# A change to a kernel

A Trainium2 kernel in raw Bass for eight cores. Each change is traced through the code before it is run; then its result is given, and at the end why.

## The inputs

From the reference program:

~~~python
D_MODEL = 1024
BATCH = 8
SEQ = 4096
DEPTH = 4
N_MIXERS = 2
ROPE_THETA = 10000.0
NORM_EPS = 1e-6
A_HEADS = 16
A_HEAD_DIM = 64
A_WIDTH = A_HEADS * A_HEAD_DIM
A_GROUPS = ((128, 1), (512, 4), (2048, 16))
A_N_GROUPS = len(A_GROUPS)
A_QKV_COLS = A_N_GROUPS * 3 * A_WIDTH
A_IN_COLS = A_QKV_COLS + A_WIDTH
B_HEADS = 16
B_KV_HEADS = 4
B_HEAD_DIM = 64
B_WIDTH = B_HEADS * B_HEAD_DIM
B_KV_WIDTH = B_KV_HEADS * B_HEAD_DIM
IDX_HEADS = 8
IDX_DIM = 64
TOPK_MAX = 256
Q_BLOCK = 128
B_SPLITS = (B_WIDTH, B_KV_WIDTH, B_KV_WIDTH, IDX_HEADS * IDX_DIM, IDX_DIM, IDX_HEADS, B_WIDTH)
B_IN_COLS = sum(B_SPLITS)
N_A_LAYERS = (DEPTH + 1) // 2
N_B_LAYERS = DEPTH // 2
def setup_inputs(seed: int = 0) -> dict:
    key = jax.random.key(seed)
    ks = jax.random.split(key, 12)
    f32 = jnp.float32
    x = jax.random.normal(ks[0], (BATCH, SEQ, D_MODEL), f32)
    c = jax.random.normal(ks[1], (BATCH, D_MODEL), f32)
    offset = jax.random.randint(ks[2], (BATCH, 1), 0, 4096, dtype=jnp.int32)
    positions = (offset + jnp.arange(SEQ, dtype=jnp.int32)[None, :]).astype(jnp.int32)
    norm_g = 1.0 + 0.02 * jax.random.normal(ks[3], (DEPTH, D_MODEL), f32)
    ada_w = 0.02 * jax.random.normal(ks[4], (DEPTH, D_MODEL, 3 * D_MODEL), f32)
    ada_b = 0.02 * jax.random.normal(ks[5], (DEPTH, 3 * D_MODEL), f32)
    a_w_in = jax.random.normal(ks[6], (N_A_LAYERS, D_MODEL, A_IN_COLS), f32) * (D_MODEL ** -0.5)
    a_w_out = jax.random.normal(ks[7], (N_A_LAYERS, A_WIDTH, D_MODEL), f32) * (A_WIDTH ** -0.5)
    b_w_in = jax.random.normal(ks[8], (N_B_LAYERS, D_MODEL, B_IN_COLS), f32) * (D_MODEL ** -0.5)
    b_w_out = jax.random.normal(ks[9], (N_B_LAYERS, B_WIDTH, D_MODEL), f32) * (B_WIDTH ** -0.5)
    final_g = 1.0 + 0.02 * jax.random.normal(ks[10], (D_MODEL,), f32)
    return {'x': x, 'c': c, 'positions': positions, 'norm_g': norm_g, 'ada_w': ada_w,
            'ada_b': ada_b, 'a_w_in': a_w_in, 'a_w_out': a_w_out, 'b_w_in': b_w_in,
            'b_w_out': b_w_out, 'final_g': final_g}
~~~

## The kernel

This version passes the check below. Parts that the changes do not touch are left out, as marked.

~~~python
import numpy as np
import ml_dtypes
import concourse.bass as bass
import concourse.mybir as mybir
from concourse.bass_utils import run_bass_kernel_spmd
from contextlib import ExitStack
F32 = mybir.dt.float32
BF16 = mybir.dt.bfloat16
I32 = mybir.dt.int32
U8 = mybir.dt.uint8
ALU = mybir.AluOpType
AF = mybir.ActivationFunctionType
AX = mybir.AxisListType.X
S = 4096
# ... lines 15 to 71 left out
    for hp in range(8):
# ... lines 73 to 114 left out
class Mem:
    def __init__(self, sb, off, end):
        self.sb, self.off, self.end = sb, off, end
    def get(self, n, dt):
        size = n * ESZ[dt]
        v = self.sb[:, self.off // 2:(self.off + size) // 2]
        self.off += (size + 255) // 256 * 256
        assert self.off <= self.end, (self.off, self.end)
        return v if dt == BF16 else v.bitcast(dt)
    def ring(self, count, n, dt):
        return [self.get(n, dt) for _ in range(count)]
class Waits:
    def __init__(self, e, sem, at):
        self.e, self.sem, self.at, self.seen = e, sem, at, {}
    def wait_ge(self, name, key):
        v = self.at[name][key]
        if self.seen.get(name, 0) < v:
            self.seen[name] = v
            self.e.wait_ge(self.sem[name], v)
# ... lines 134 to 145 left out
NRP = 3
COMPUTE = ("ci", "x", "sw", "v", "gt", "S", "P", "bS", "bP", "bex", "wi", "is", "o", "tr", "md",
           "qb", "ve", "ex", "th", "ndc", "sq", "sqr", "uta", "rl", "ca", "wtk", "tbs", "aca",
# ... lines 149 to 155 stand in the diff
def merged(a, b):
    ta, tb = sum(w for w, _ in a) or 1.0, sum(w for w, _ in b) or 1.0
    i = j = 0
    ca = cb = 0.0
    out = []
    while i < len(a) or j < len(b):
# ... lines 162 to 170 left out
class Prog:
# ... lines 172 to 174 left out
        self.at = {n: {} for n in COMPUTE + DMAS}
# ... lines 176 to 178 left out
    def mark(self, name, key, times=1):
        assert key not in self.at[name], (name, key)
        self.top[name] += times * (16 if name in DMAS else 1)
        self.at[name][key] = self.top[name]
        self.newest[name] = key
    def sg(self, name, key, times=1):
        by = 16 if name in DMAS else 1
        self.made[name] += by * times
        assert self.made[name] == self.at[name][key], (name, key, self.made[name], self.at[name][key])
        return self.sem[name], by
    def last(self, *names):
        return [(n, self.newest[n]) for n in names if n in self.newest]
    def build(self):
# ... lines 192 to 195 left out
        self.pos = dt("pos", [1, S], I32, kind="ExternalInput").ap()
# ... lines 197 to 201 left out
        self.awin = dt("awin", [2, 8, 10, 128, 8, 128], F32, kind="ExternalInput").ap()
# ... lines 203 to 207 left out
        self.out = dt("out", [S, D], F32, kind="ExternalOutput").ap()
        self.yTd = dt("yT_scr", [D, S], BF16, kind="Internal").ap()
        self.gbd = dt("gb_scr", [4, 128, D], F32, kind="Internal").ap()
        self.QTd = dt("QT_scr", [32, 128, 8, 128], BF16, kind="Internal").ap()
        self.QiTd = dt("QiT_scr", [8, 128, 4, 512], BF16, kind="Internal").ap()
        self.GTd = dt("GT_scr", [32, 64, 16, 128], BF16, kind="Internal").ap()
# ... lines 214 to 219 stand in the diff
            self.cb = es.enter_context(nc.sbuf_tensor("cbs", [128, CB_N], BF16))
            self.cf = es.enter_context(nc.sbuf_tensor("cfs", [128, CF_N], F32))
            self.sm = es.enter_context(nc.sbuf_tensor("small", [128, 512], F32))
# ... lines 223 to 227 left out
            self.sem = {n: es.enter_context(nc.semaphore(f"s_{n}")) for n in COMPUTE + DMAS if self.top[n]}
            block = es.enter_context(nc.Block())
            @block.tensor
            def _(e):
                self.tensor_program(e, Waits(e, self.sem, self.at))
            @block.scalar
            def _(e):
                self.scalar_program(e, Waits(e, self.sem, self.at))
            @block.vector
            def _(e):
                self.vector_program(e, Waits(e, self.sem, self.at))
            @block.gpsimd
            def _(e):
                self.gpsimd_program(e, Waits(e, self.sem, self.at))
            @block.sync
            def _(e):
                self.sync_program(e, Waits(e, self.sem, self.at))
# ... lines 245 to 247 left out
    def psb(self, bank, n=1):
        return self.ps[:, bank * 512:(bank + n) * 512]
    def lay_out(self):
        SB = self.SB
        self.UT = Mem(SB, UT_OFF, TAB_OFF).get(32768, BF16)
        self.UT3 = self.UT.rearrange("p (k t) -> p k t", k=8)
        self.TAB = Mem(SB, TAB_OFF, REG_OFF).get(8192, BF16)
        m = Mem(SB, REG_OFF, SIDE_OFF)
# ... lines 256 to 262 stand in the diff
        m = Mem(SB, SIDE_OFF, SIDE_END)
        self.b_yq = m.get(1024, BF16)
        self.b_dc = m.get(16, F32)
        m = Mem(SB, SIDE_END, REG_END)
        self.qb = m.ring(2, 512, BF16)
        m.get(1024, BF16)
        self.o_fg = Mem(SB, m.off, REG_END).get(1024, F32)
        self.t1 = m.ring(NRP, 512, F32)
# ... lines 271 to 282 left out
        q0, k0, v0 = m.get(4096, BF16), m.get(4096, BF16), m.get(4096, BF16)
        q1, k1, v1 = m.get(4096, BF16), m.get(4096, BF16), m.get(4096, BF16)
        self.a_QT, self.a_KT, self.a_V = [q0, q1], [k0, k1], [v0, v1]
        self.a_nd = m.get(8192, F32)
        self.a_PT = m.ring(3, 1024, BF16)
        self.a_yb = m.ring(2, 512, BF16)
# ... lines 289 to 314 left out
        self.b_qi = m.get(2048, BF16)
        self.b_rl = m.ring(3, 1024, F32)
        m = Mem(SB, TAB_OFF + 4 * K1, REG_OFF)
        self.b_junk0 = (m.get(4096, U8), m.get(4096, BF16))
        m = Mem(SB, REG_OFF, SIDE_OFF)
        self.b_junk1 = (m.get(4096, U8), m.get(4096, BF16))
    def plan_all(self):
# ... lines 322 to 328 stand in the diff
        self.xjoin = []
        self.join = []
# ... lines 331 to 347 left out
    def pp(self):
        self.npp += 1
        return (self.npp - 1) % 4
# ... lines 351 to 353 left out
    def piece(self, kind, ap):
        k = len(self.pieces)
        slot = sum(p["kind"] == "in" for p in self.pieces) % NWB
        self.pieces.append(dict(k=k, kind=kind, ap=ap, slot=slot, end=None))
        return k
    def place_pieces(self):
# ... lines 360 to 362 left out
        for i, st in enumerate(self.steps):
# ... lines 364 to 393 left out
        order = {"C": 0, "L": 1}
        for i, st in enumerate(self.steps):
# ... lines 396 to 411 left out
    def add(self, k, **kw):
        kw["k"] = k
        self.steps.append(kw)
        return kw
# ... lines 416 to 476 left out
        self.join = self.last("ld", "md", "xh", "sq", "tr", "uta", "utd", "gbs")
# ... lines 478 to 500 left out
    def st_x(self, l, piece, tc, dst):
# ... lines 502 to 504 left out
        st = dict(k="X", l=l, piece=piece, tc=tc, bank=b, free=list(self.bank[b]), i=i, tab=list(self.tab) + self.xjoin)
# ... lines 506 to 509 left out
        self.bank[b] = [("t2", i)]
        self.pieces[piece]["end"] = ("x", i)
        b2 = self.pp()
        nx = dict(k="R", i=i, tc=tc, dst=dst, bank=b2)
        return st, nx
    def st_r(self, nx):
# ... lines 516 to 521 left out
        if nx["dst"][0] == "ob":
            self.plan_ob(nx, 1)
        return nx
    def plan_ob(self, st, times):
        slot = self.nob % 2
        st["o"], st["oslot"], st["oprev"] = self.nob, slot, self.obn[slot]
        self.nob += 1
        self.mark(f"ob{slot}", st["o"], times)
# ... lines 530 to 536 stand in the diff
        def emit_proj(s):
            kind, u, tc = s
            hp, g = order[u]
            first = u < 2
            if kind == "V":
                if tc == 0:
                    s_piece[0] = self.piece("in", self.awin[la, hp, 3 * g + 2])
# ... lines 544 to 558 left out
            st = self.add("AX", l=l, u=u0 + u, g=g, tp=tp, half=half, j=j, piece=s_piece[0], kind=kind, bank=b[0],
                          free=list(self.bank[b[half]]), tab=self.tab + self.xjoin)
# ... lines 561 to 575 left out
            if tp == 3:
                pend.append(dict(k="AL", u=u0 + u, qk="QK".index(kind), last=[(f"xs{i % 3}", i) for i in (j - 2, j - 1, j)],
                                 join=self.join0 if first else []))
        def flush():
            while pend:
                st = pend.pop(0)
                if st["k"] == "AL":
                    self.mark(f"aq{st['u'] % 2}", (st["u"], st["qk"]), 4)
                self.steps.append(st)
# ... lines 585 to 591 stand in the diff
            d = DIL[g]
            nb = 32 // d
            U = u0 + u
            if kind == "S":
                self.add("S", l=l, u=U, s=j, g=g, free=list(self.bank[4] + self.bank[5]),
                         join=self.join0 if u == 0 else [])
# ... lines 598 to 602 left out
                if n >= 3:
                    self.aprev[U, j] = (u0 + (n - 3) // 16, min((n - 3) % 16 + 1, 15))
                self.bank[4] = [("ex", (U, j))]
                self.bank[5] = []
                return
            self.add("P", l=l, u=U, s=j, g=g, free=list(self.bank[6] + self.bank[7]))
# ... lines 609 to 638 stand in the diff
        def att_steps(u):
            out = []
            for s in range(17):
                if s < 16:
                    out.append((1.0, ("S", u, s)))
# ... lines 644 to 649 left out
        for u in range(24):
            nxt = proj_steps(u + 1) if u + 1 < 24 else self.wob_steps(l, [("S", (u0 + 22, 15))] + self.last("ad", "xs0", "xs1", "xs2"))
            for s in merged(att_steps(u), nxt):
                if s[0] in ("S", "P"):
                    emit_att(s)
                elif s[0] == "W":
# ... lines 656 to 664 stand in the diff
        return [(1.0, ("W", l, kc)) for kc in range(8)]
    def emit_w(self, s):
        _, l, kc = s
        w = self.awout if l % 2 == 0 else self.bwout
        p = self.piece("out", w[l // 2].rearrange("(k p) n -> p k n", p=128)[:, kc, :])
# ... lines 670 to 682 left out
    def plan_out(self, l, src, nxt, order, ahead=0):
# ... lines 684 to 688 left out
        for q in range(9):
            if q < 8:
                tc = order[q]
                for t4 in range(4):
# ... lines 693 to 698 left out
                    free = []
# ... lines 700 to 729 left out
        self.join = self.last("o", "tr", "ha", "sq", "xh", "uta", "utd", "wob", "hs0", "hs1", "hs2", "hs3", "hs4", "hs5", "hs6", "hs7")
# ... lines 731 to 734 left out
    def plan_b(self, l, src, last):
        lb = l // 2
        bw = self.bwin[lb]
        self.join0 = self.join
# ... lines 739 to 744 left out
        def rope(pc, dst):
            k = self.piece("in", bw[pc])
            for tc in range(8):
                st, nx = self.st_x(l, k, tc, dst)
# ... lines 749 to 766 left out
        self.bank[b] = [("wtk", l)]
        self.pieces[k]["end"] = ("wi", l)
        return self.plan_batt(l, bw, src, last)
    def plan_batt(self, l, bw, src, last):
# ... lines 771 to 792 left out
        def tick():
            clock[0] += 1
            while fin and fin[0][0] <= clock[0]:
                step_d(*fin.pop(0)[2])
# ... lines 797 to 846 left out
        def emit_bg(s):
# ... lines 848 to 852 left out
            elif kind == "I":
                _, n, t, c0, h = s
# ... lines 855 to 857 left out
                b, free = pair()
                key = (l, n, t, h, c0)
                self.add("I", l=l, n=n, t=t, h=h, c=c0, cw=cw, i=i, bank=b, free=free, rfree=relu[i % 3], key=key,
                         prev=ia_prev.get((t, c0)) if h else None,
# ... lines 862 to 910 left out
        def emit_s(i):
# ... lines 912 to 915 left out
            b, free = pair()
# ... lines 917 to 1004 left out
        order = list(range(7, -1, -1))
# ... lines 1006 to 1009 left out
        self.join = self.last("bS", "bP", "is", "bex", "rl", "ca", "aca", "ia", "u", "mk", "acd", "rc", "y6", "g5",
                              "d1", "d3", "yq", "ql0", "ql1", "qil")
# ... lines 1012 to 1014 left out
    def tensor_program(self, e, w):
        for st in self.steps:
# ... lines 1017 to 1024 left out
                self.pe_v(e, w, st)
            elif k == "S":
                self.pe_a_scores(e, w, st)
# ... lines 1028 to 1034 stand in the diff
                self.pe_transposes(e, w, st)
            elif k == "O":
                self.pe_out(e, w, st)
# ... lines 1038 to 1050 left out
        for name, key in events:
# ... lines 1052 to 1056 left out
    def pe_chunk(self, e, w, st, name, key, tc=None):
        tc = st["tc"] if tc is None else tc
        w3 = self.wbuf(st["piece"])
        w.wait_ge("cast", st["piece"])
        w.wait_ge("uta", (st["l"], tc, 5))
        w.wait_ge("utd", (st["l"], tc, 7))
        for name_, key_ in st["free"]:
            w.wait_ge(name_, key_)
        for kc in range(8):
            mm = e.matmul(self.psb(st["bank"]), lhsT=w3[:, kc, :], rhs=self.UT3[:, kc, tc * 512:(tc + 1) * 512],
                          start=(kc == 0), stop=(kc == 7))
        mm.then_inc(*self.sg(name, key))
# ... lines 1069 to 1071 left out
        bank = self.psb(st["bank"] + half)
# ... lines 1073 to 1076 left out
        for name, key in st["free"]:
# ... lines 1078 to 1088 left out
        for name, key in st["free"]:
            w.wait_ge(name, key)
        e.matmul(self.psb(st["bank"]), lhsT=self.cb[:, CB_SWAP:CB_SWAP + 128], rhs=self.qb[i % 2], start=True,
                 stop=True).then_inc(*self.sg("sw", i))
# ... lines 1093 to 1101 left out
        for name, key in st["free"]:
# ... lines 1103 to 1107 left out
                mm = e.matmul(self.psb(st["bank"])[:, jj * 128:(jj + 1) * 128],
                              lhsT=UTd[:, kc, r_, b_ * 128:(b_ + 1) * 128], rhs=w3[:, kc, :],
                              start=(kc == 0), stop=(kc == 7))
# ... lines 1111 to 1121 left out
        for name, key in st["free"]:
# ... lines 1123 to 1139 left out
        for name, key in st["free"]:
# ... lines 1141 to 1167 left out
        for name, key in st["free"]:
            w.wait_ge(name, key)
        for kc in range(8):
            mm = e.matmul(self.psb(st["bank"]), lhsT=cbc[:, kc, :], rhs=ws[:, kc, :], start=(kc == 0), stop=(kc == 7))
# ... lines 1172 to 1208 left out
        for name, key in st["free"]:
# ... lines 1210 to 1213 left out
                mm = e.matmul(self.psb(st["bank"])[:, jj * 128:(jj + 1) * 128],
                              lhsT=self.UT3[:, kc, J * 128:(J + 1) * 128], rhs=w3[:, kc, :],
                              start=(kc == 0), stop=(kc == 7))
# ... lines 1217 to 1220 left out
        for name, key in st["free"]:
# ... lines 1222 to 1224 left out
                mm = e.matmul(self.psb(st["bank"])[:, J * 8:(J + 1) * 8], lhsT=self.UT3[:, kc, J * 128:(J + 1) * 128],
                              rhs=w3[:, kc, 0:8], start=(kc == 0), stop=(kc == 7))
# ... lines 1227 to 1232 left out
        for name, key in st["free"]:
            w.wait_ge(name, key)
        for c1 in range(0, cw, 512):
            cn = min(512, cw - c1)
            mm = e.matmul(self.psb(st["bank"] + c1 // 512)[:, 0:cn], lhsT=Qi3[p0:p0 + 64, h // 2, t * 128:(t + 1) * 128],
                          rhs=self.b_Ki[p0:p0 + 64, c + c1:c + c1 + cn], start=True, stop=True)
# ... lines 1239 to 1244 left out
        for name, key in st["free"]:
            w.wait_ge(name, key)
        for e_ in range(2):
            e.matmul(self.psb(sl + e_), lhsT=self.b_KT[64 * e_:64 * e_ + 64, p * 4096 + j * 128:p * 4096 + (j + 1) * 128],
                     rhs=qb[64 * e_:64 * e_ + 64, p * 512:(p + 1) * 512], start=True, stop=False)
        for e_ in range(2):
# ... lines 1251 to 1253 left out
    def pe_b_pv(self, e, w, st):
# ... lines 1255 to 1257 left out
        w.wait_ge("ve", (st["l"], 1, 7))
        for name, key in st["free"]:
            w.wait_ge(name, key)
        for e_ in range(2):
# ... lines 1262 to 1264 left out
    def scalar_program(self, e, w):
        for st in self.steps:
            k = st["k"]
            if k == "consts":
                w.wait_ge("c0", 0)
                e.activation(out=self.sm[:, 384:392], in_=self.sm[:, 392:400], func=AF.Silu).then_inc(*self.sg("ci", 0))
            elif k == "tb":
                self.act_table(e, w, st)
            elif k == "X":
# ... lines 1274 to 1277 left out
                e.activation(out=self.qb[i % 2], in_=self.psb(st["bank"]), func=AF.Copy).then_inc(*self.sg("qb", i))
            elif k == "V":
# ... lines 1280 to 1282 left out
                if u >= 2:
                    w.wait_ge("P", (u - 2, 15))
                e.activation(out=self.a_V[u % 2][:, J0 * 128:(J0 + 4) * 128], in_=self.psb(st["bank"]),
# ... lines 1286 to 1298 stand in the diff
                self.act_norm(e, w, st)
            elif k == "N2":
                self.act_ut(e, w, st)
            elif k == "BV":
# ... lines 1303 to 1306 left out
                e.activation(out=self.b_V4[:, J0:J0 + 4, 2 * p:2 * p + 2, 0:64],
                             in_=self.psb(st["bank"]).rearrange("p (j e c) -> p j e c", j=4, e=2),
                             func=AF.Copy).then_inc(*self.sg("ve", (l, p, J0 // 4)))
            elif k == "WI":
                w.wait_ge("wi", st["l"])
                e.activation(out=self.wtok[:, :], in_=self.psb(st["bank"])[:, 0:256], func=AF.Copy,
                             scale=IDX_SCALE).then_inc(*self.sg("wtk", st["l"]))
            elif k == "BG":
                key = (st["l"], st["p"], st["tc"])
                w.wait_ge("gt", key)
# ... lines 1317 to 1341 left out
        which = st["which"]
# ... lines 1343 to 1345 left out
    def act_a_exp(self, e, w, st):
# ... lines 1347 to 1350 left out
        w.wait_ge("S", (u, s))
        if self.aprev.get((u, s)) is not None:
            w.wait_ge("P", self.aprev[u, s])
        P3 = self.a_PT[self.aslot[u, s]].rearrange("p (e q) -> p e q", e=2)
# ... lines 1355 to 1371 stand in the diff
        sm = self.sm
        self.wait_all(w, st.get("join", []))
        for i in range(4):
# ... lines 1375 to 1385 left out
            e.activation(out=self.norm_xh(tag, g, i), in_=self.norm_h(tag, g, i), func=AF.Square,
                         accum_out=sm[:, tt:tt + 1]).then_inc(*self.sg("sq", (tag, g, i)))
# ... lines 1388 to 1390 left out
    def act_ut(self, e, w, st):
        tag, g, l, tc = st["tag"], st["g"], st["l"], st["tc"]
        self.wait_all(w, st.get("join", []))
# ... lines 1394 to 1406 left out
        for name, key in st["rfree"]:
            w.wait_ge(name, key)
        e.activation(out=self.b_rl[i % 3][:, 0:cw], in_=self.psb(st["bank"], 2)[:, 0:cw],
                     func=AF.Relu).then_inc(*self.sg("rl", (l, i)))
# ... lines 1411 to 1426 left out
        l, n, it, t = st["l"], st["n"], st["it"], st["t"]
# ... lines 1428 to 1440 left out
    def vector_program(self, e, w):
        for st in self.steps:
# ... lines 1443 to 1451 left out
            elif k == "X":
                i = st["i"]
                c0 = st["tc"] * 512
                w.wait_ge("x", i)
                w.wait_ge("qb", i)
                if i >= NRP:
                    w.wait_ge("ad", i - NRP)
                self.wait_all(w, st["tab"])
                e.tensor_tensor(out=self.t2[i % NRP], in0=self.psb(st["bank"]), in1=self.TAB[:, c0:c0 + 512],
                                op=ALU.mult).then_inc(*self.sg("t2", i))
            elif k == "AX" and st["half"]:
                self.dve_rope(e, w, st)
            elif k == "R":
                i = st["i"]
                c0 = 4096 + st["tc"] * 512
                w.wait_ge("sw", i)
                if i >= NRP:
                    w.wait_ge("ad", i - NRP)
                e.tensor_tensor(out=self.t1[i % NRP], in0=self.psb(st["bank"]), in1=self.TAB[:, c0:c0 + 512],
                                op=ALU.mult).then_inc(*self.sg("t1", i))
            elif k == "S":
                self.dve_band(e, w, st)
            elif k == "E":
# ... lines 1475 to 1480 stand in the diff
                self.dve_residual(e, w, st)
            elif k == "N1":
# ... lines 1483 to 1499 left out
            elif k == "MK":
# ... lines 1501 to 1503 left out
                self.wait_all(w, st["prev"])
                e.tensor_scalar(out=self.b_mk[t][:, 0:ncols], in0=self.b_sc[t][:, 0:ncols],
                                scalar1=self.bs[:, 8 + t:9 + t], scalar2=NEG_BIG, op0=ALU.is_le,
                                op1=ALU.mult).then_inc(*self.sg("mk", (l, n, t)))
# ... lines 1508 to 1518 left out
    def dve_rope(self, e, w, st):
        j, tp = st["j"], st["tp"]
        po = self.psb(st["bank"], 2).rearrange("p (w i) -> p w i", w=2)
# ... lines 1522 to 1525 left out
        for name, ring, c0 in (("t2", self.a_tc, tp * 512), ("t1", self.a_ts, 2048 + tp * 512)):
# ... lines 1527 to 1541 left out
        which = st["which"]
# ... lines 1543 to 1584 left out
    def dve_mod(self, e, w, st):
        j, l, cc = st["j"], st["l"], st["cc"]
        pp = self.psb(st["bank"])
# ... lines 1588 to 1595 left out
        c0 = 192 + l * 24 + cc * 4
        w.wait_ge("ld", (j, "t"))
        e.tensor_reduce(out=self.sm[:, c0:c0 + 4], in_=tmp, axis=AX, op=ALU.add).then_inc(*self.sg("ld", (j, "r")))
        if cc >= 4:
            h0 = (cc - 4) * 512
            w.wait_ge("abb", l)
            n = self.layers.index(l)
            if cc == 4 and n:
                w.wait_ge("gbs", self.layers[n - 1])
            e.tensor_tensor(out=self.i_gbt[:, h0:h0 + 512], in0=pp, in1=self.i_abb[:, h0:h0 + 512],
                            op=ALU.add).then_inc(*self.sg("ld", (j, "g")))
    def dve_mod_end(self, e, w, st):
        l, sm = st["l"], self.sm
        m0 = 192 + l * 24
        w.wait_ge("c1", 0)
        w.wait_ge("c2", 0)
# ... lines 1612 to 1615 left out
        e.scalar_tensor_tensor(out=sm[:, 96 + l * 8:104 + l * 8], in0=sm[:, m0 + 8:m0 + 16], scalar=1.0,
                               in1=sm[:, 160 + l * 8:168 + l * 8], op0=ALU.add,
                               op1=ALU.mult).then_inc(*self.sg("ld", (l, "b")))
        e.tensor_copy(out=sm[:, 128 + l * 8:136 + l * 8],
                      in_=sm[:, m0:m0 + 8]).then_inc(*self.sg("ld", (l, "c")))
    def dve_band(self, e, w, st):
# ... lines 1622 to 1624 left out
        w.wait_ge("ex", (u, s))
        e.tensor_tensor(out=P3, in0=P3,
                        in1=self.cb[:, CB_BAND:CB_BAND + cols].unsqueeze(1).to_broadcast([128, 2, cols]),
                        op=ALU.mult).then_inc(*self.sg("bm", (u, s)))
    def dve_a_evict(self, e, w, st):
        u, G, g = st["u"], st["G"], st["g"]
# ... lines 1631 to 1662 stand in the diff
        w.wait_ge("gb", st["l"])
        w.wait_ge(f"wl{k % NST}", k)
        e.tensor_tensor(out=self.o_wob[:, kc * 1024:(kc + 1) * 1024], in0=self.wst[k % NST], in1=self.o_gb,
                        op=ALU.mult).then_inc(*self.sg("wob", k))
# ... lines 1667 to 1677 left out
    def dve_rstd(self, e, w, st):
        tag, g, sm = st["tag"], st["g"], self.sm
# ... lines 1680 to 1684 left out
        e.reciprocal(out=sm[:, 32 + 4 * g:36 + 4 * g], in_=ms).then_inc(*self.sg("nc", (tag, g, "r")))
    def dve_ut(self, e, w, st):
        tag, g, l, tc = st["tag"], st["g"], st["l"], st["tc"]
        self.wait_all(w, st.get("join", []))
# ... lines 1689 to 1738 left out
    def dve_bis_init(self, e, w, st):
# ... lines 1740 to 1742 left out
        cs = slice(t0, 4)
# ... lines 1744 to 1777 left out
        l, n, it, t = st["l"], st["n"], st["it"], st["t"]
# ... lines 1779 to 1786 left out
    def dve_update(self, e, w, st):
        l, n, it = st["l"], st["n"], st["it"]
        bs = self.bs
        st0, st1 = 32 + 4 * it, 36 + 4 * it
        if st["k"] == "UD":
            a, b, tag = 2 if n == 0 else 0, 2 if n == 7 else 3, "d"
            w.wait_ge("u", (l, n, "c", it, b - 1))
            e.scalar_tensor_tensor(out=bs[:, 20 + a:20 + b], in0=bs[:, 16 + a:16 + b], scalar=TOPK - 0.5,
                                   in1=bs[:, st0 + a:st0 + b], op0=ALU.is_gt,
                                   op1=ALU.mult).then_inc(*self.sg("u", (l, n, "ind", it, tag)))
# ... lines 1797 to 1811 left out
    def gpsimd_program(self, e, w):
        for st in self.steps:
# ... lines 1814 to 1816 left out
            elif k == "R":
                self.pool_rope(e, w, st)
# ... lines 1819 to 1829 stand in the diff
                e.memset(self.b_V, 1.0).then_inc(*self.sg("vms", st["l"]))
            elif k == "d5":
                w.wait_ge("d4r", st["key"])
                w.wait_ge("d4g", st["key"])
                e.tensor_tensor(out=self.b_rd[0:64, :], in0=self.b_rd[0:64, :], in1=self.b_gq[0:64, :],
                                op=ALU.mult).then_inc(*self.sg("g5", st["key"]))
    def pool_cast(self, e, w, st):
# ... lines 1837 to 1842 left out
        if p["prev"] is not None:
            w.wait_ge(*p["prev"])
        b = self.wgt if p["kind"] == "gate" else self.wbf[p["slot"]]
        e.tensor_copy(out=b, in_=self.wst[k % NST]).then_inc(*self.sg("cast", k))
    def pool_rope(self, e, w, st):
        i, tc, dst = st["i"], st["tc"], st["dst"]
        t1, t2 = self.t1[i % NRP], self.t2[i % NRP]
        w.wait_ge("t2", i)
        w.wait_ge("t1", i)
# ... lines 1852 to 1859 left out
        e.tensor_tensor(out=out, in0=t1, in1=t2, op=ALU.add).then_inc(*self.sg("ad", i))
# ... lines 1861 to 1870 left out
    def sync_program(self, e, w):
        for st in self.steps:
# ... lines 1873 to 1885 left out
            elif k == "tabst":
                w.wait_ge("tbs", "cos")
                e.dma_start(out=self.TABd[:, :], in_=self.TAB).then_inc(*self.sg("tabst", 0))
            elif k == "G":
                y, G = st["y"], st["G"]
                w.wait_ge("yb", y)
                e.dma_start(out=self.yTd[st["hp"] * 128:(st["hp"] + 1) * 128, G * 512:(G + 1) * 512],
                            in_=self.a_yb[y % 2]).then_inc(*self.sg(f"yo{y % 2}", y))
            elif k == "GB":
                l = st["l"]
                self.wait_all(w, st["join"])
                w.wait_ge("gbs", l)
                e.dma_start(out=self.o_gb, in_=self.gbd[l]).then_inc(*self.sg("gb", l))
            elif k == "FG":
                self.wait_all(w, st["join"])
                e.dma_start(out=self.o_fg, in_=self.fg.partition_broadcast(128)).then_inc(*self.sg("fg", st["l"]))
# ... lines 1902 to 1910 left out
            elif k == "F":
                for i in range(4):
                    l, n, tt = st["l"], 4 * st["g"] + i, 4 * st["tc"] + i
                    w.wait_ge("fin", n)
                    e.dma_start(out=self.out[tt * 128:(tt + 1) * 128, :],
# ... lines 1916 to 1921 stand in the diff
                self.dma_heads_load(e, w, st)
            elif k == "tabla":
# ... lines 1924 to 1928 left out
            elif k == "QI":
                self.wait_all(w, st["prev"])
                e.dma_start(out=self.b_qi, in_=self.QiTd[st["n"]].rearrange("p a q -> p (a q)")
                            ).then_inc(*self.sg("qil", (st["l"], st["n"])))
            elif k == "LQ":
                sq = st["sq"]
                self.wait_all(w, st["prev"])
# ... lines 1936 to 1939 left out
            elif k == "tabld":
                self.wait_all(w, st["join"])
                w.wait_ge("tabst", 0)
                e.dma_start(out=self.TAB, in_=self.TABd[:, :]).then_inc(*self.sg("tabld", st["l"]))
        for i in range(8):
            w.wait_ge(f"hs{i}", self.newest[f"hs{i}"])
    def dma_consts(self, e):
        e.dma_start(out=self.sm[:, 392:400], in_=self.cT[:, :]).then_inc(*self.sg("c0", 0))
        e.dma_start(out=self.cf[:, :], in_=self.cfd[:, :]).then_inc(*self.sg("k1", 0))
        e.dma_start(out=self.cb[:, :], in_=self.cbd[:, :]).then_inc(*self.sg("k0", 0))
        e.dma_start(out=self.sm[:, 288:384], in_=self.adabT[:, :]).then_inc(*self.sg("c1", 0))
# ... lines 1951 to 2002 left out
        _, which, a = st["dst"]
# ... lines 2004 to 2009 left out
    def dma_halves_store(self, e, w, st):
# ... lines 2011 to 2013 left out
        sem, by = self.sg(f"xs{j % 3}", j, 2)
        for s_ in range(2):
            w.wait_ge("ad", ("a", j, s_))
            e.dma_start(out=self.QKd[u % 2, st["qk"], s_, tp], in_=self.a_st[j % 3][:, 512 * s_:512 * s_ + 512]
                        ).then_inc(sem, by)
    def dma_heads_load(self, e, w, st):
# ... lines 2020 to 2022 left out
        self.wait_all(w, st["last"])
        if u >= 2:
            w.wait_ge("S", (u - 2, 15))
        sem, by = self.sg(f"aq{u % 2}", (u, qk), 4)
        for e_ in range(2):
            for s_ in range(2):
                p0 = 64 * e_ + 32 * s_
                e.dma_start(out=buf[p0:p0 + 32, :].rearrange("d (t c) -> d t c", t=8),
                            in_=self.QKd[u % 2, qk, s_].rearrange("p (t e d) c -> e d (p t) c", t=2, e=2)[e_]
                            ).then_inc(sem, by)
    def dma_table_a(self, e, w, st):
        self.wait_all(w, st["join"])
        w.wait_ge("tabst", 0)
        sem, by = self.sg("tabla", st["l"], 4)
        for t in range(2):
            for which in range(2):
# ... lines 2039 to 2044 stand in the diff
        sem, by = self.sg(f"ob{st['oslot']}", o, 2)
        for e_ in range(2):
            e.dma_start(out=self.GTd[4 * tc:4 * tc + 4, :, 2 * p + e_, :].rearrange("b d q -> d b q"),
                        in_=self.b_ob[st["oslot"]][64 * e_:64 * e_ + 64, :].rearrange("p (b q) -> p b q", b=4)
                        ).then_inc(sem, by)
# ... lines 2050 to 2114 left out
~~~

## The check

Each version is built for the chip and then run in the instruction-level simulator with its race detector on. The run must end, and the outputs must be finite and agree with the reference within bounds. A version can fail by a data race, a semaphore race, a deadlock, NaN or inf, wrong values, a read of memory that it has not written, or a refusal by the build. The simulator fills memory that was never written with NaN and refuses most reads of bytes that still belong to an earlier tile.

## Change 1, to the kernel above

~~~diff
--- before.py
+++ after.py
@@ -149,7 +149,7 @@
            "t2", "t1", "bm", "ev", "rcp", "nm", "wob", "ha", "nc", "xh", "utd", "ia", "u", "mk", "acd", "rc", "y6",
            "sg", "ld", "tb", "fin",
            "cast", "ad", "yb", "g5", "vms")
-DMAS = ("wl0", "wl1", "k0", "k1", "c0", "c1", "c2", "pos", "xs0", "xs1", "xs2", "aq0", "aq1", "tabla", "ad0", "ad1", "abb", "gbs", "tabst", "tabld",
+DMAS = ("wl0", "wl1", "k0", "k1", "c0", "c1", "c2", "pos", "xs0", "xs1", "xs2", "aq0", "aq1", "tabla", "n1", "n2", "n3", "q0", "q1", "q2", "q3", "ad0", "ad1", "abb", "gbs", "tabst", "tabld",
         "xl0", "xl1", "xl2", "xl3", "xl4", "xl5", "yo0", "yo1", "hl0", "hl1", "hl2", "hl3",
         "hs0", "hs1", "hs2", "hs3", "hs4", "hs5", "hs6", "hs7", "yl0", "yl1", "gb", "fg",
         "ob0", "ob1", "ql0", "ql1", "qil", "d1", "d2", "d3", "d4r", "d4g", "yq")
@@ -214,6 +214,8 @@
         self.TABd = dt("TAB_scr", [128, 8192], BF16, kind="Internal").ap()
         self.QKd = dt("QK_scr", [2, 2, 2, 4, 128, 512], BF16, kind="Internal").ap()
         self.dend = dt("den_scr", [32, 2048], F32, kind="Internal").ap()
+        self.adend = dt("aden_scr", [2, 4096], F32, kind="Internal").ap()
+        self.ardend = dt("arden_scr", [2, 4096], F32, kind="Internal").ap()
         self.rdend = dt("rden_scr", [32, 2048], F32, kind="Internal").ap()
         with ExitStack() as es:
             self.SB = es.enter_context(nc.sbuf_tensor("SB", [128, SB_BYTES // 2], BF16))
@@ -256,7 +258,7 @@
         self.wst = m.ring(NST, 1024, F32)
         self.wbf = m.ring(NWB, 1024, BF16)
         m = Mem(SB, SIDE_OFF, SIDE_END)
-        self.a_th, self.a_sg = m.get(512, F32), m.get(512, F32)
+        self.a_th = m.get(512, F32)
         m = Mem(SB, SIDE_OFF, SIDE_END)
         self.b_th = m.get(512, F32)
         self.b_ob = m.ring(2, 512, BF16)
@@ -322,7 +324,8 @@
         self.steps = []
         self.pieces = []
         self.bank = [[] for _ in range(8)]
-        self.nx = self.npp = self.nrope = self.nyo = self.nu = self.nob = 0
+        self.yb_at = {}
+        self.nh = self.nx = self.npp = self.nrope = self.nyo = self.nu = self.nob = 0
         self.obn = [None, None]
         self.hs_at = {}
         self.adlast, self.aslot, self.aprev, self.nm0, self.wob_last = {}, {}, {}, {}, {}
@@ -530,7 +533,7 @@
         self.obn[slot] = (f"ob{slot}", st["o"])
     def plan_a(self, l):
         la = l // 2
-        order = [(hp, g) for hp in range(8) for g in (2, 1, 0)]
+        order = [(hp, g) for hp in range(8) for g in (0, 1, 2)]
         u0 = self.nu
         self.nu += 24
         pend = []
@@ -585,7 +588,45 @@
         s_piece = [None]
         g_piece = [None]
         banks = []
+        nstep = [0]
+        h0 = self.nh
+        self.nh += 8
+        chain = []
         self.join0 = self.join
+        def step_n(k, h, u):
+            self.add("A" + k, l=l, h=h, u=u)
+            if k == "n1":
+                self.mark("n1", h, 2)
+            elif k == "n2":
+                self.mark("n2", h)
+            elif k == "n3":
+                self.mark("rcp", h)
+                self.mark("n3", h)
+            else:
+                for q in range(4):
+                    self.mark(f"q{q}", h, 2)
+        def tick():
+            if chain:
+                step_n(*chain.pop(0))
+        def gate(hp, G):
+            if G == 0:
+                while chain:
+                    tick()
+                g_piece[0] = self.piece("gate", self.awin[la, hp, 9])
+            b = self.pp()
+            y = self.nyo
+            self.nyo += 1
+            h = h0 + hp
+            self.add("G", l=l, u=h, h=h, G=G, hp=hp, piece=g_piece[0], bank=b, free=list(self.bank[b]), y=y)
+            self.mark("gt", (h, G))
+            self.mark("th", (h, G))
+            self.mark("nm", (h, G, 0))
+            self.mark("nm", (h, G, 1))
+            self.mark("yb", y)
+            self.yb_at[h, G] = y
+            self.mark(f"yo{y % 2}", y)
+            self.bank[b] = [("nm", (h, G, 0))]
+            self.pieces[g_piece[0]]["end"] = ("gt", (h, G))
         def emit_att(s):
             kind, u, j = s
             hp, g = order[u]
@@ -609,30 +650,18 @@
             self.mark("P", (U, j))
             if j % 2 == 1:
                 G = j // 2
-                self.add("E", l=l, u=U, G=G, g=g, join=(self.join0 if u == 0 else []) + self.last("yb"))
+                prev = [("yb", self.yb_at[h0 + hp - 1, G])] if g == 0 and hp else []
+                self.add("E", l=l, u=U, G=G, g=g, join=(self.join0 if u == 0 else []) + prev)
                 self.mark("ev", (U, G))
                 self.bank[6] = [("ev", (U, G))]
                 self.bank[7] = []
-                if g == 2:
+                if g == 0:
                     self.mark("ndc", (U, G))
                     self.bank[7] = [("ndc", (U, G))]
-                if g == 0:
-                    if G == 0:
-                        g_piece[0] = self.piece("gate", self.awin[la, hp, 9])
-                    b = self.pp()
-                    y = self.nyo
-                    self.nyo += 1
-                    self.add("G", l=l, u=U, G=G, hp=hp, piece=g_piece[0], bank=b, free=list(self.bank[b]), y=y)
-                    self.mark("gt", (U, G))
-                    self.mark("th", (U, G))
-                    self.mark("rcp", (U, G))
-                    self.mark("nm", (U, G, 0))
-                    self.nm0[y] = (U, G, 0)
-                    self.mark("nm", (U, G, 1))
-                    self.mark("yb", y)
-                    self.mark(f"yo{y % 2}", y)
-                    self.bank[b] = [("nm", (U, G, 0))]
-                    self.pieces[g_piece[0]]["end"] = ("gt", (U, G))
+                if g == 2 and G == 7:
+                    chain.extend((k, h0 + hp, U) for k in ("n1", "n2", "n3", "n4"))
+            elif g == 0 and hp:
+                gate(hp - 1, j // 2)
         def proj_steps(u):
             return [(2.4, ("Q", u, t)) for t in range(8)] + [(2.4, ("K", u, t)) for t in range(8)] + \
                 [(2.2, ("V", u, t)) for t in range(8)]
@@ -656,9 +685,14 @@
                     self.emit_w(s)
                 else:
                     emit_proj(s)
+                nstep[0] += 1
+                if nstep[0] % 2 == 0:
+                    tick()
             flush()
+        for G in range(8):
+            gate(7, G)
         self.y_done = {tc: [(f"yo{y % 2}", y) for y in (self.nyo - 8 + tc, self.nyo - 9 + tc)] for tc in range(8)}
-        self.join = self.last("x", "S", "P", "gt", "ex", "ve", "th", "ndc", "bm", "ev", "nm", "ad", "yb", "yo0", "yo1", "xs0", "xs1", "xs2", "t1")
+        self.join = self.last("x", "S", "P", "gt", "ex", "ve", "n1", "n2", "n3", "q0", "q1", "q2", "q3", "rcp", "th", "ndc", "bm", "ev", "nm", "ad", "yb", "yo0", "yo1", "xs0", "xs1", "xs2", "t1")
         self.join_y = self.join
     def wob_steps(self, l, join):
         self.wob_join = join
@@ -1028,7 +1062,7 @@
             elif k == "P":
                 self.pe_a_pv(e, w, st)
             elif k == "G":
-                self.pe_chunk(e, w, st, "gt", (st["u"], st["G"]), tc=st["G"])
+                self.pe_chunk(e, w, st, "gt", (st["h"], st["G"]), tc=st["G"])
             elif k == "M":
                 self.pe_mod(e, w, st)
             elif k == "N2":
@@ -1286,13 +1320,13 @@
                              func=AF.Copy).then_inc(*self.sg("ve", (u, J0 // 4)))
             elif k == "S":
                 self.act_a_exp(e, w, st)
-            elif k == "E" and st["g"] == 2:
+            elif k == "E" and st["g"] == 0:
                 self.act_a_den(e, w, st)
             elif k == "G":
-                key = (st["u"], st["G"])
+                key = (st["h"], st["G"])
                 w.wait_ge("gt", key)
                 if st["y"] >= 1:
-                    w.wait_ge("nm", self.nm0[st["y"] - 1])
+                    w.wait_ge("yb", st["y"] - 1)
                 e.activation(out=self.a_th, in_=self.psb(st["bank"]), func=AF.Tanh,
                              scale=0.5).then_inc(*self.sg("th", key))
             elif k == "N1":
@@ -1355,17 +1389,11 @@
         sin = self.psb(4, 2).rearrange("p (e q) -> p e q", e=2)
         e.activation(out=P3[:, :, 0:cols], in_=sin[:, :, 0:cols], func=AF.Exp,
                      scale=0.125).then_inc(*self.sg("ex", (u, s)))
-    def nd_view(self, G, which):
-        nd2 = self.a_nd.rearrange("p (w t) -> p w t", w=2)
-        r0 = 2 * G
-        return nd2.rearrange("p w (i r) -> p w r i", r=16)[:, which, r0:r0 + 2, :]
     def act_a_den(self, e, w, st):
         u, G = st["u"], st["G"]
         self.wait_all(w, st["join"])
         w.wait_ge("P", (u, 2 * G + 1))
-        if G == 0 and (u - 1, 7, 1) in self.at["nm"]:
-            w.wait_ge("nm", (u - 1, 7, 1))
-        e.activation(out=self.nd_view(G, 1), in_=self.psb(7).rearrange("p (r i) -> p r i", r=2),
+        e.activation(out=self.a_nd[:, 4096 + G * 512:4096 + (G + 1) * 512], in_=self.psb(7),
                      func=AF.Copy).then_inc(*self.sg("ndc", (u, G)))
     def act_norm(self, e, w, st):
         tag, g = st["tag"], st["g"]
@@ -1475,6 +1503,9 @@
                 self.dve_a_evict(e, w, st)
             elif k == "G":
                 self.dve_a_gate(e, w, st)
+            elif k == "An3":
+                w.wait_ge("n2", st["h"])
+                e.reciprocal(out=self.a_dc(), in_=self.a_dc()).then_inc(*self.sg("rcp", st["h"]))
             elif k == "W":
                 self.dve_wob(e, w, st)
             elif k == "O":
@@ -1631,32 +1662,30 @@
         nd2 = self.a_nd.rearrange("p (w t) -> p w t", w=2)
         w.wait_ge("P", (u, 2 * G + 1))
         self.wait_own(w, "ev")
-        if g == 2:
+        if g == 0:
             self.wait_all(w, st["join"])
-            e.tensor_copy(out=self.nd_view(G, 0),
-                          in_=self.psb(6).rearrange("p (r i) -> p r i", r=2)).then_inc(*self.sg("ev", (u, G)))
+            e.tensor_copy(out=nd2[:, 0, G * 512:(G + 1) * 512], in_=self.psb(6)).then_inc(*self.sg("ev", (u, G)))
             return
-        po = self.psb(6, 2).rearrange("p (w i) -> p w i", w=2)
         if g == 1:
+            po = self.psb(6, 2).rearrange("p (w i) -> p w i", w=2)
             w.wait_ge("ndc", (u - 1, 7))
             r_, b0 = G // 2, (4 * G) % 8
             av = nd2.rearrange("p w (i r) -> p w r i", r=4)[:, :, r_, b0 * 128:b0 * 128 + 512]
         else:
-            av = nd2[:, :, G * 512:(G + 1) * 512]
+            po = self.psb(6, 2).rearrange("p (w r i) -> p w r i", w=2, r=2)
+            av = nd2.rearrange("p w (i r) -> p w r i", r=16)[:, :, 2 * G:2 * G + 2, :]
         e.tensor_tensor(out=av, in0=po, in1=av, op=ALU.add).then_inc(*self.sg("ev", (u, G)))
+    def a_dc(self):
+        return self.sm[:, 400:464]
     def dve_a_gate(self, e, w, st):
-        u, G = st["u"], st["G"]
+        h, G = st["h"], st["G"]
         nd2 = self.a_nd.rearrange("p (w t) -> p w t", w=2)
-        num, den = nd2[:, 0, G * 512:(G + 1) * 512], nd2[:, 1, G * 512:(G + 1) * 512]
-        w.wait_ge("ev", (u, G))
-        e.reciprocal(out=den, in_=den).then_inc(*self.sg("rcp", (u, G)))
-        w.wait_ge("th", (u, G))
-        if st["y"]:
-            w.wait_ge("yb", st["y"] - 1)
-        e.scalar_tensor_tensor(out=self.a_sg, in0=self.a_th, scalar=1.0, in1=self.psb(st["bank"]), op0=ALU.add,
-                               op1=ALU.mult).then_inc(*self.sg("nm", (u, G, 0)))
-        w.wait_ge("rcp", (u, G))
-        e.tensor_tensor(out=num, in0=num, in1=den, op=ALU.mult).then_inc(*self.sg("nm", (u, G, 1)))
+        num, rden = nd2[:, 0, G * 512:(G + 1) * 512], nd2[:, 1, G * 512:(G + 1) * 512]
+        w.wait_ge("th", (h, G))
+        e.scalar_tensor_tensor(out=self.a_th, in0=self.a_th, scalar=1.0, in1=self.psb(st["bank"]), op0=ALU.add,
+                               op1=ALU.mult).then_inc(*self.sg("nm", (h, G, 0)))
+        w.wait_ge(f"q{G // 2}", h)
+        e.tensor_tensor(out=num, in0=num, in1=rden, op=ALU.mult).then_inc(*self.sg("nm", (h, G, 1)))
     def dve_wob(self, e, w, st):
         k, kc = st["piece"], st["kc"]
         self.wait_all(w, st["join"])
@@ -1819,11 +1848,11 @@
             elif k == "AX" and st["half"]:
                 self.pool_halves(e, w, st)
             elif k == "G":
-                u, G, y = st["u"], st["G"], st["y"]
-                w.wait_ge("nm", (u, G, 1))
+                h, G, y = st["h"], st["G"], st["y"]
+                w.wait_ge("nm", (h, G, 1))
                 if y >= 2:
                     w.wait_ge(f"yo{y % 2}", y - 2)
-                e.tensor_tensor(out=self.a_yb[y % 2], in0=self.a_nd[:, G * 512:(G + 1) * 512], in1=self.a_sg,
+                e.tensor_tensor(out=self.a_yb[y % 2], in0=self.a_nd[:, G * 512:(G + 1) * 512], in1=self.a_th,
                                 op=ALU.mult).then_inc(*self.sg("yb", y))
             elif k == "vms":
                 self.wait_all(w, st["join"])
@@ -1916,6 +1945,8 @@
                                 in_=self.o_n[n % 8]).then_inc(*self.sg(f"hs{n % 8}", (l, n)))
             elif k == "R" and st["dst"][0] == "ob":
                 self.dma_rope_store(e, w, st)
+            elif k in ("An1", "An2", "An3", "An4"):
+                self.dma_a_den(e, w, st)
             elif k == "AS":
                 self.dma_halves_store(e, w, st)
             elif k == "AL":
@@ -2039,6 +2070,28 @@
                 e.dma_start(out=self.a_tab[64 * t:64 * t + 64, which * 2048:which * 2048 + 2048].rearrange("p (a c) -> p a c", a=4),
                             in_=self.TABd[64 * t:64 * t + 64, which * 4096:which * 4096 + 4096].rearrange(
                                 "p (a t c) -> t p a c", a=4, t=2)[t]).then_inc(sem, by)
+    def dma_a_den(self, e, w, st):
+        h, k = st["h"], st["k"]
+        den = self.a_nd[:, 4096:8192]
+        if k == "An1":
+            w.wait_ge("ev", (st["u"], 7))
+            sem, by = self.sg("n1", h, 2)
+            for e_ in range(2):
+                e.dma_start(out=self.adend[e_:e_ + 1, :], in_=den[64 * e_:64 * e_ + 1, :]).then_inc(sem, by)
+        elif k == "An2":
+            w.wait_ge("n1", h)
+            e.dma_start(out=self.a_dc(), in_=self.adend.rearrange("e (p i) -> (e p) i", i=64)).then_inc(*self.sg("n2", h))
+        elif k == "An3":
+            w.wait_ge("rcp", h)
+            e.dma_start(out=self.ardend.rearrange("e (p i) -> (e p) i", i=64), in_=self.a_dc()).then_inc(*self.sg("n3", h))
+        else:
+            w.wait_ge("n3", h)
+            for q in range(4):
+                sem, by = self.sg(f"q{q}", h, 2)
+                cs = slice(q * 1024, (q + 1) * 1024)
+                for e_ in range(2):
+                    e.dma_start(out=den[64 * e_:64 * e_ + 64, cs],
+                                in_=self.ardend[e_:e_ + 1, cs].partition_broadcast(64)).then_inc(sem, by)
     def dma_gate_store(self, e, w, st):
         o, p, tc = st["o"], st["p"], st["tc"]
         w.wait_ge("sg", (st["l"], p, tc))
~~~

### Trace

1. Hunks in order.
 - DMAS gains `n1 n2 n3 q0..q3`.
 - DRAM scratch `adend` and `ardend`, each [2, 4096] F32, is added.
 - `a_sg` goes; `a_th` (512 F32) stays.
 - `yb_at` and `nh` are added.
 - Group order becomes (0, 1, 2).
 - `step_n`, `tick`, `gate` and `chain` are added. Gates of a head move into the next head's g = 0 unit, and those of head 7 to a tail.
 - E's join and the `ndc` marks move to g = 0.
 - The final join list gains names.
 - PE, ACT, DVE and Pool gate code is keyed by h. `nd_view` goes, `act_a_den` writes a contiguous block, and the eviction forms swap.
 - `a_dc` is `sm[:, 400:464]`; An3 does a reciprocal on DVE.
 - The sync engine gains `dma_a_den`.

2. Order of emission, heads 0 and 1. Units 0, 1, 2 are head 0 with g = 0, 1, 2. At unit 2, P j=15 adds E with G=7, then `chain` receives n1..n4 with h = 0, U = 2. Ticks after every second step pop some of them. Unit 3 is g = 0, hp = 1; its P j=0 calls `gate(0, 0)`. Could a gate precede its q loads? `while chain: tick()` at G == 0 empties the chain first, so An1..An4 always stand before G(0, 0).

3. Does E find `yb_at`? Unit 3, j=0 emits gate G=0; j=1 emits E with G=0, whose `prev` reads `yb_at[h0 + 0, 0]`, just set. Middle: j=6 sets G=3, j=7 reads it. Last: j=14 sets G=7, j=15 reads it. Head 7's gates come after `flush()` in the tail, with no later E in the layer. There is no KeyError.

4. Overwrite of `a_nd` by the next head. DVE, g = 0: `self.wait_all(w, st["join"])`, then a copy into num block G. ACT likewise waits, then writes den block G. The join holds `yb` of gate (h-1, G). Pool's `yb` follows `nm (h,G,1)`, the DVE read of num and rden. That DVE instruction waited `q{G//2}`, and both q DMAs cover blocks 2q and 2q+1. So reads and the DMA write of that block are done before either overwrite. For hp = 0 the `join0` clause covers all eight G of the layer's first unit. Ordered.

5. Accumulation. For g = 1, `w.wait_ge("ndc", (u - 1, 7))` now names unit u-1, which is g = 0 in the new order, where `ndc` is marked. ACT's eight den blocks are therefore visible. `self.wait_own(w, "ev")` is the line for DVE's own earlier writes; its body is left out. For g = 2, DVE has already waited on `ndc` in g = 1. g = 0 initialises every block: 8 × 512 = 4096 columns of num and of den, before any add. No unwritten read.

6. Shape of the g = 2 add. `psb(6, 2)` has 1024 columns per partition as w=2, r=2, i=256. The SBUF view is w, r, i with steps 4096, 1, 16 and shape 2 × 2 × 256. Token index i·16 + r with r in 2G..2G+1 matches what `nd_view` used for num and den separately. Is it too many dimensions? The Trainium skill lists the tensor-tensor layout as three 3-D patterns, and says partitions come from a separate channel count, so three free dims fit. One input is PSUM and one SBUF, which is allowed. The g = 0 form is contiguous 512 in natural token order, as the old g = 0 add was.

7. Denominator chain, h = 0. An1 waits `ev (2, 7)`; that count includes all earlier `ev`. It reads rows 0 and 64 of den, 4096 each, into `adend`, adding 2 × 16 = 32. An2 waits 32, then loads `adend` as [128, 64]: (e p) with p = 64, i = 64, 8192 values, mergeable because rows are contiguous. DVE waits `n2` and inverts in place. An3 on sync waits `rcp` and stores. An4 waits `n3`, then issues eight DMAs, two per q semaphore, 32 each. The old code divided elementwise per partition, so rows 0..63 share one denominator if den is replicated within each head's half; the stationary operand that makes it is in left-out lines. What `partition_broadcast(64)` gives on a [1, 1024] slice is not shown; the printed analogue is `self.fg.partition_broadcast(128)`, whose declared shape is left out, so this stays a small open point.

8. Scratch reuse at h = 1. An1 for h = 1 rewrites `adend` after unit 5's `ev`. The sync engine itself already passed `n3` of h = 0, which follows `rcp` and `n2`, so the old read is over. `a_dc` is rewritten by An2 after that same `n3` wait, so its store has finished reading. `ardend` is rewritten by An3 of h = 1 after `rcp` of h = 1; that follows unit 5, hence unit 3's E steps, hence gates G=0..7, hence q0..q3 of h = 0 in full. No read is left in flight.

9. Semaphore counts. q0 goes 32, 64, ...; the wait for h is 32(h+1). Head h+1's increments are issued only after every head h gate, so partial counts of two heads never mix. The warning that two DMAs on one semaphore can hide an unfinished one does not bite, since the wait takes the total of both. `n1` likewise. `sg` is called once with times 2 and `mark` uses 2, so the assertion holds.

10. In-place `a_th`. ACT writes it after `yb` y-1. DVE waits `th (h,G)`, overwrites it with (th+1)·gate and increments `nm (h,G,0)`. Pool waits `nm (h,G,1)`, a larger value on the same counter, so the product is complete. The removed DVE wait on `yb` y-1 is implied through `th`. PSUM: ACT reads the gate bank before `th`, DVE after it, and the next PE write to the bank waits `nm (h,G,0)`. No conflict.

11. Banks 6 and 7 at g = 0: DVE reads 6, ACT reads 7, and the next P waits `ev` and `ndc`. For g = 1 and 2, DVE reads both and bank 7's list is empty, but `ev` in bank 6's list covers both.

12. Deadlock. Each new wait names an earlier step or another engine's part of the same step: An3 on sync waits `rcp`, which DVE raises in An3; An3 on DVE waits An2, which waits An1, which waits an earlier `ev`. Every engine walks `self.steps` in the same order. The gate weight's reuse through `prev` sits in left-out placement lines; successive gate pieces are three units apart, and the last is two units after gate (6, 7).

13. Tail and layer end. Eight gates follow unit 23 and its W steps. W writes `o_wob` after `S (u0+22, 15)`, which is unaffected. `y_done` uses nyo-8+tc and nyo-9+tc, still G = tc of head 7 and its predecessor, covering both parities. The join takes `yb`, `nm`, `th` and the new DMA names, so later tiles over `a_nd` and `a_th` wait.

14. `sm[:, 400:464]`: printed uses reach 400 (`392:400`), and the tensor is 512 wide. Any use of columns above 400 is in left-out lines. An2 writes all 128 × 64 before the reciprocal reads them. Seven more semaphores stay below the 256 on the core, of which some are reserved.

15. Weighing. No fault was met. The riskiest new access is the q DMA into den while neighbouring blocks are gated and refilled; `w.wait_ge(f"q{G // 2}", h)` together with E's `yb` join closes it. What remains is the broadcast shape and the hidden columns of `sm`. The forecast is that the version passes.

Verdict before the run: it passes the check (chance of passing: 86 in 100).

### Result

The version passed the check.

## Why change 1 passed

A near version failed with a semaphore race:

~~~text
SemaphoreRace: DVE (I-84144) waits for semaphore $170 s_n4 >= 32, which can be met by SP (I-105106) (incremented it to 16), SP (I-105107) (incremented it to 32) and also by SP (I-105111) (incremented it to 96), SP (I-105112) (incremented it to 112): on hardware the wait may pass after either.
~~~

From that version to this one:

~~~diff
--- before.py
+++ after.py
@@ -150,5 +150,5 @@
            "sg", "ld", "tb", "fin",
            "cast", "ad", "yb", "g5", "vms")
-DMAS = ("wl0", "wl1", "k0", "k1", "c0", "c1", "c2", "pos", "xs0", "xs1", "xs2", "aq0", "aq1", "tabla", "n1", "n2", "n3", "n4", "ad0", "ad1", "abb", "gbs", "tabst", "tabld",
+DMAS = ("wl0", "wl1", "k0", "k1", "c0", "c1", "c2", "pos", "xs0", "xs1", "xs2", "aq0", "aq1", "tabla", "n1", "n2", "n3", "q0", "q1", "q2", "q3", "ad0", "ad1", "abb", "gbs", "tabst", "tabld",
         "xl0", "xl1", "xl2", "xl3", "xl4", "xl5", "yo0", "yo1", "hl0", "hl1", "hl2", "hl3",
         "hs0", "hs1", "hs2", "hs3", "hs4", "hs5", "hs6", "hs7", "yl0", "yl1", "gb", "fg",
@@ -605,5 +605,5 @@
             else:
                 for q in range(4):
-                    self.mark("n4", (h, q), 2)
+                    self.mark(f"q{q}", h, 2)
         def tick():
             if chain:
@@ -693,5 +693,5 @@
             gate(7, G)
         self.y_done = {tc: [(f"yo{y % 2}", y) for y in (self.nyo - 8 + tc, self.nyo - 9 + tc)] for tc in range(8)}
-        self.join = self.last("x", "S", "P", "gt", "ex", "ve", "n1", "n2", "n3", "n4", "rcp", "th", "ndc", "bm", "ev", "nm", "ad", "yb", "yo0", "yo1", "xs0", "xs1", "xs2", "t1")
+        self.join = self.last("x", "S", "P", "gt", "ex", "ve", "n1", "n2", "n3", "q0", "q1", "q2", "q3", "rcp", "th", "ndc", "bm", "ev", "nm", "ad", "yb", "yo0", "yo1", "xs0", "xs1", "xs2", "t1")
         self.join_y = self.join
     def wob_steps(self, l, join):
@@ -1685,5 +1685,5 @@
         e.scalar_tensor_tensor(out=self.a_th, in0=self.a_th, scalar=1.0, in1=self.psb(st["bank"]), op0=ALU.add,
                                op1=ALU.mult).then_inc(*self.sg("nm", (h, G, 0)))
-        w.wait_ge("n4", (h, G // 2))
+        w.wait_ge(f"q{G // 2}", h)
         e.tensor_tensor(out=num, in0=num, in1=rden, op=ALU.mult).then_inc(*self.sg("nm", (h, G, 1)))
     def dve_wob(self, e, w, st):
@@ -2088,5 +2088,5 @@
             w.wait_ge("n3", h)
             for q in range(4):
-                sem, by = self.sg("n4", (h, q), 2)
+                sem, by = self.sg(f"q{q}", h, 2)
                 cs = slice(q * 1024, (q + 1) * 1024)
                 for e_ in range(2):
~~~

The place most likely to break is the return of the reciprocals into den, four column quarters of two DMAs each, which DVE consumes a quarter at a time. Each quarter has its own semaphore: `self.mark(f"q{q}", h, 2)`, `self.sg(f"q{q}", h, 2)` and `w.wait_ge(f"q{G // 2}", h)`. The two DMAs add 16 each, so for head h (from 0) the wait is for 32(h+1), the total of every DMA issued on that semaphore so far. The next head's pair is issued only after its own An3, which follows the gates that waited for this pair.

The near version put all eight DMAs on `n4`, 32 per quarter, 128 per head. Its message shows DVE waiting for `s_n4 >= 32`, which SP I-105106 and I-105107 can meet, and also I-105111 and I-105112. Counting two DMAs to a quarter, these are the first head's q=0 pair and, at 96 and 112, the last DMA of q=2 and the first of q=3. DMAs issued from one engine need not finish in issue order, so 32 could be reached by other quarters' increments while quarter 0 was unwritten. The DMA page gives the rule: two DMAs in flight on one semaphore can fill each other's count.

The rest of the chain is ordered: `ev` before An1, `n1`, `n2`, `rcp`, `n3`, and `yb` before den is refilled.

On a chip. No chip run of this version is shown, and a pass in the simulator leaves that open.

The trace in hindsight. The forecast was right. Step 9 decided it: only one head's pair is ever in flight on a q semaphore, and the wait takes the total.

In step 8, "hence gates G=0..7, hence q0..q3 of h = 0 in full" runs through "unit 3's E steps"; it holds because E with G waits for the `yb` of gate G.

Step 7 rested on den being replicated in left-out lines and on the shape that `partition_broadcast(64)` gives, since the declared shape of `fg` is not printed; step 12 on piece placement; step 14 on unseen columns of `sm`; step 5 on the body of `wait_own`. The pass settles these for the simulator: the broadcast builds, and no clash in `sm` or deadlock appeared.

To carry over. When a load is split so that a consumer can start on an early part, check that each part waited for separately has its own semaphore, or that every increment that its wait does not count is ordered after the wait or after the increments that the wait counts.
